# A change to a kernel

A Trainium2 kernel in raw Bass. Each change is traced through the code before it is run; then its result is given, and at the end why.

## The inputs

From the reference program:

~~~python
D_MODEL = 1024
BATCH = 1
SEQ = 2048
DEPTH = 1
DEC_BATCH = 8
DEC_SEQ = 1
PAST_LEN = 2048
PAGE_SIZE = 128
HEAD_DIM = 64
N_HEADS = 8
D_ATT = N_HEADS * HEAD_DIM
D_CONV = D_MODEL - D_ATT
D_MIX = D_ATT + D_CONV
DILATED_CFGS = ((128, 1), (512, 4), (2048, 16))
WIN_MAX = max(w for w, _ in DILATED_CFGS)
ATT_BLK = 128
CONV_W = 31
NUM_BUCKETS = 32
MAX_DISTANCE = WIN_MAX
N_GROUPS = 4
EXPERTS_PER_GROUP = 8
N_EXPERTS = N_GROUPS * EXPERTS_PER_GROUP
TOP_K = 2
D_EXPERT = 512
EXPERT_BLK = 128
EPS = 1e-6
NEG_INF = -1e30
D_IN = 3 * D_ATT + 2 * D_CONV
kernel_name = 'hybrid_dilated_attn_conformer_conv_hmoe_step'
_drawn_inputs = setup_inputs
def setup_inputs(seed: int = 0) -> dict:
    key = jax.random.key(seed)
    ks = jax.random.split(key, 26)
    nrm = lambda k, s, sc: jax.random.normal(k, s, jnp.float32) * sc
    D = D_MODEL
    return {
        'x_prompt': nrm(ks[0], (BATCH, SEQ, D), 1.0),
        'x_sample': nrm(ks[1], (DEC_BATCH, DEC_SEQ, D), 1.0),
        'cache_k': nrm(ks[2], (DEPTH, DEC_BATCH, WIN_MAX, N_HEADS, HEAD_DIM), 1.0),
        'cache_v': nrm(ks[3], (DEPTH, DEC_BATCH, WIN_MAX, N_HEADS, HEAD_DIM), 1.0),
        'state_conv': nrm(ks[4], (DEPTH, DEC_BATCH, CONV_W - 1, D_CONV), 0.5),
        'c_prompt': nrm(ks[5], (BATCH, D), 1.0),
        'c_sample': nrm(ks[6], (DEC_BATCH, D), 1.0),
        'rel_bias': nrm(ks[7], (NUM_BUCKETS, N_HEADS), 0.1),
        'w_ada': nrm(ks[8], (DEPTH, D, 6 * D), 0.5 * D ** -0.5),
        'b_ada': nrm(ks[9], (DEPTH, 6 * D), 0.01),
        'g_norm1': 1.0 + nrm(ks[10], (DEPTH, D), 0.01),
        'w_in': nrm(ks[11], (DEPTH, D, D_IN), D ** -0.5),
        'conv_w': nrm(ks[12], (DEPTH, CONV_W, D_CONV), CONV_W ** -0.5),
        'conv_b': nrm(ks[13], (DEPTH, D_CONV), 0.01),
        'ln_g': 1.0 + nrm(ks[14], (DEPTH, D_CONV), 0.01),
        'ln_b': nrm(ks[15], (DEPTH, D_CONV), 0.01),
        'w_out': nrm(ks[16], (DEPTH, D_MIX, D), D_MIX ** -0.5),
        'g_norm2': 1.0 + nrm(ks[17], (DEPTH, D), 0.01),
        'w_router_group': nrm(ks[18], (DEPTH, D, N_GROUPS), D ** -0.5),
        'b_router_group': nrm(ks[19], (DEPTH, N_GROUPS), 0.01),
        'w_router_expert': nrm(ks[20], (DEPTH, D, N_EXPERTS), D ** -0.5),
        'b_router_expert': nrm(ks[21], (DEPTH, N_EXPERTS), 0.01),
        'w_expert_gate': nrm(ks[22], (DEPTH, N_EXPERTS, D, D_EXPERT), D ** -0.5),
        'w_expert_up': nrm(ks[23], (DEPTH, N_EXPERTS, D, D_EXPERT), D ** -0.5),
        'w_expert_down': nrm(ks[24], (DEPTH, N_EXPERTS, D_EXPERT, D), D_EXPERT ** -0.5),
        'g_final': 1.0 + nrm(ks[25], (D,), 0.01),
    }
def setup_inputs(seed=0):
    import zlib
    import numpy as np
    out = dict(_drawn_inputs(seed))
    spreads = {}
    factors = {'rel_bias': 8.0,
     'b_ada': 3.798,
     'g_norm1': 5.799,
     'conv_b': 8.0,
     'ln_g': 8.0,
     'ln_b': 8.0,
     'g_norm2': 7.69,
     'b_router_group': 8.0,
     'b_router_expert': 15.304,
     'g_final': 32.063}
    for name, (base, spread) in spreads.items():
        noise = np.random.default_rng([zlib.crc32(name.encode()), seed]).standard_normal(out[name].shape)
        drawn = base * np.exp(spread * noise) if base else spread * noise
        out[name] = jnp.asarray(drawn.astype(out[name].dtype))
    for name, factor in factors.items():
        out[name] = (out[name] * factor).astype(out[name].dtype)
    return out
~~~

## The kernel

This version passes the check below. Parts that the changes do not touch are left out, as marked.

~~~python
from contextlib import ExitStack
import math
import numpy as np
import concourse.bass as bass
import concourse.mybir as mybir
from concourse.alu_op_type import AluOpType as ALU
F32 = mybir.dt.float32
F32R = mybir.dt.float32r
I32 = mybir.dt.int32
U32 = mybir.dt.uint32
ACT = mybir.ActivationFunctionType
AX = mybir.AxisListType
ds = bass.ds
P = 128
SEQ = 2048
DEC = 8
D = 1024
KD = D // P
HEADS = 8
DH = 64
DATT = HEADS * DH
DCONV = D - DATT
KC = DCONV // P
# ... lines 24 to 36 left out
TILES = SEQ // P
ALLT = TILES + 1
ROWS = SEQ + DEC
# ... lines 40 to 50 left out
def constant_columns():
# ... lines 52 to 59 left out
    row = np.arange(P)
    parts["batchsel"] = np.zeros((P, 2 * DEC))
    for g in range(2):
        parts["batchsel"][row, g * DEC + 4 * g + row // 32] = 1.0
# ... lines 64 to 75 left out
    for b, dil in enumerate(DILATIONS):
# ... lines 77 to 84 left out
    for b, dil in enumerate(DILATIONS):
# ... lines 86 to 92 left out
    for r in row:
# ... lines 94 to 99 left out
    for name, a in parts.items():
        at[name] = (n, a.shape[1])
        cols.append(np.asarray(a, np.float32))
        n += a.shape[1]
    return at, np.ascontiguousarray(np.concatenate(cols, axis=1))
def decoder_step(nc, t, const_at, stop_after=99):
    with ExitStack() as whole:
        def persistent(name, shape, dt=F32):
            return whole.enter_context(nc.sbuf_tensor(name, shape, dt))
        K = persistent("K", [P, const_at["band"][0]])
        def const(name, rows=P):
            n, w = const_at[name]
            return K[0:rows, n:n + w]
        scratch = {
            "mod": nc.dram_tensor("mod_rows", [DEC + 1, 6 * D], F32).ap(),
            "q": nc.dram_tensor("q_rows", [SEQ, DATT], F32).ap(),
            "conv": nc.dram_tensor("conv_cols", [DCONV, SEQ], F32).ap(),
            "dec": nc.dram_tensor("decode_rows", [4, DEC, DATT], F32).ap(),
            "vec": nc.dram_tensor("band_vectors", [HEADS, 3 * VEC], F32).ap(),
            "band": nc.dram_tensor("band_rows", [3, P, HEADS, VEC], F32).ap(),
            "num": nc.dram_tensor("branch_rows", [3, SEQ, DATT], F32).ap(),
            "stat": nc.dram_tensor("branch_stats", [3, SEQ, 2 * HEADS], F32).ap(),
            "new": nc.dram_tensor("newest_scores", [2, DEC * HEADS], F32).ap(),
            "mix": nc.dram_tensor("decode_mix", [DEC, D], F32).ap(),
            "x2": nc.dram_tensor("x2_rows", [ROWS, D], F32).ap(),
            "h2": nc.dram_tensor("h2_rows", [ROWS, D], F32).ap(),
            "slot": nc.dram_tensor("slot_tokens", [NEXP * CAP, 1], I32).ap(),
            "y": nc.dram_tensor("expert_rows", [MAXBLK * P, D], F32).ap(),
        }
        state = {
            "decbias": persistent("decbias", [DEC * HEADS, 3 * P + 3]),
            "ct": persistent("CT", [P, KD, 32]),
        }
        setup_and_projection(nc, t, scratch, const, K, const_at, state)
        with ExitStack() as both:
            for name, shape in (("dec_k", [P, DEC, 3, DATT]), ("dec_v", [P, DEC, 3, DATT]), ("dec_q", [P, DEC, DATT])):
                state[name] = both.enter_context(nc.sbuf_tensor(name, shape, F32))
            lasting = stage_semaphores(nc, both)
            state["dec_in"] = [lasting(f"dec_{x}_in") for x in "qkv"]
            if stop_after >= 2:
                prompt_attention(nc, t, scratch, const, state)
            if stop_after >= 3:
                decode_mixers(nc, t, scratch, const, const_at, state)
        if stop_after >= 4:
            state["token"] = persistent("token", [P, ALLT], I32)
            for name in ("rank", "expert", "weight"):
                state[name] = persistent(name, [P, ALLT, 2])
# ... lines 147 to 153 stand in the diff
        if stop_after >= 6:
            combine_and_normalise(nc, t, scratch, const, state)
        return scratch
def stage_semaphores(nc, ctx):
    mine = []
    def sem(name):
        mine.append(nc.alloc_semaphore(name))
        return mine[-1]
    def give_back():
        nc.clear_and_free_semaphores(mine)
        nc.all_engine_barrier()
    ctx.callback(give_back)
    return sem
# ... lines 167 to 170 left out
    first = max(s for s in starts if s <= tile)
    later = [s for s in starts if s > tile]
    return first, (later[0] if later else TILES) - 1
def setup_and_projection(nc, t, dr, const, K, const_at, state):
# ... lines 175 to 180 left out
    DECT = TILES
    with ExitStack() as ctx:
        def sb(name, shape, dt=F32):
            return ctx.enter_context(nc.sbuf_tensor(name, shape, dt))
        def ps(name, shape):
            return ctx.enter_context(nc.psum_tensor(name, shape, F32))
        sem = stage_semaphores(nc, ctx)
        WH, WL = (sb(x, [P, CHUNKS, KD, 512], F32R) for x in ("WIN_H", "WIN_L"))
        X, H, GS, SIG = sb("X", [P, D]), sb("H", [P, D]), sb("GS", [P, 2 * D]), sb("SIG", [P, DCONV])
# ... lines 190 to 192 left out
        SSQ, MS, RSTD = sb("SSQ", [P, 1]), sb("MS", [P, 1]), sb("RSTD", [P, 1])
        SHIFT, GAIN = GS[:, 0:D], GS[:, D:]
# ... lines 195 to 199 left out
        CN, SG, CW = H[0:32], X[0:32], GS[0:TAPS + 1, 0:DCONV]
# ... lines 201 to 219 left out
        x_in, ssq_ready, ms_ready, rstd_ready, h_half, h_ready = sem("x_in"), sem("ssq_ready"), sem("ms_ready"), sem("rstd_ready"), sem("h_half"), sem("h_ready")
# ... lines 221 to 244 left out
        with nc.Block() as block:
            @block.sync
            def _(sp):
                sp.dma_start(K[:], t["constants"][:, 0:early]).then_inc(ident_in, 16)
                sp.dma_start(CN[0:DEC], t["c_sample"]).then_inc(c_in, 16)
                sp.dma_start(CN[DEC:32], t["c_prompt"].to_broadcast([32 - DEC, D])).then_inc(c_in, 16)
                w_ada = t["w_ada"][0].rearrange("(k p) n -> p k n", p=P)
                w_in = t["w_in"][0].rearrange("(k p) n -> p k n", p=P)
                for s in range(ADA + 4 * CHUNKS):
                    if s == 5:
                        sp.wait_ge(silu_ready, 1)
                        sp.dma_start(X[:], t["x_prompt"][0, 0:P, :]).then_inc(x_in, 16)
# ... lines 257 to 284 left out
                for i in range(TILES):
                    sp.wait_ge(h_ready, i + 1)
                    if i + 1 < TILES:
                        sp.dma_start(X[:], t["x_prompt"][0, (i + 1) * P:(i + 2) * P, :]).then_inc(x_in, 16)
                    else:
                        sp.dma_start(X[0:DEC], t["x_sample"][:, 0, :]).then_inc(x_in, 16)
                        for n, dst in enumerate((SHIFT, GAIN)):
                            sp.dma_start(dst[0:DEC], dr["mod"][0:DEC, n * D:(n + 1) * D]).then_inc(dmods_in, 16)
# ... lines 293 to 314 left out
            def _(pool):
# ... lines 316 to 321 left out
                for q in range(4):
                    pool.dma_start(G1Q[q * 32:q * 32 + 32], gains[q].to_broadcast([32, 2, P])).then_inc(g_in, 16)
# ... lines 324 to 334 left out
                for i in range(ALLT):
                    pool.wait_ge(ssq_ready, i + 1)
                    pool.tensor_tensor(MS[:], SSQ[:], const("eps"), ALU.add).then_inc(ms_ready, 1)
                    pool.wait_ge(ms_ready, i + 1)
                    pool.tensor_tensor(RSTD[:], MS[:], const("neghalf"), ALU.pow).then_inc(rstd_ready, 1)
# ... lines 340 to 364 left out
            def _(act):
                bias = t["b_ada"][0:1, 0:FIRST * 512].rearrange("o (n q c) -> q o n c", q=4, c=P)
                for q in range(4):
                    act.dma_start(BA[q * 32:q * 32 + 32], bias[q].to_broadcast([32, FIRST, P])).then_inc(b_in, 16)
# ... lines 369 to 383 left out
                def squares(tile, rows):
                    act.wait_ge(x_in, tile * 16 + 16)
                    if tile == 0:
                        act.wait_ge(vec_out, 32)
                    nc.scalar.activation(H[0:rows], X[0:rows], ACT.Square, scale=D ** -0.5, accum_out=SSQ[0:rows]).then_inc(ssq_ready, 1)
# ... lines 389 to 468 left out
            def _(dve):
# ... lines 470 to 472 left out
                nc.vector.tensor_copy(RBX.rearrange("p (a b) -> p a b", a=DEC), RB[0:BUCKETS + 1, None, :].to_broadcast([BUCKETS + 1, DEC, HEADS])).then_inc(rbx_ready, 1)
                dve.wait_ge(b_in, 16 * 4)
                dve.wait_ge(g_in, 16 * 4)
                for n in range(FIRST):
# ... lines 477 to 479 left out
                    if n < FIRST // 2:
                        dve.sem_inc(mod_ready, 1)
# ... lines 482 to 489 left out
                def modulated(tile, rows):
                    dve.wait_ge(rstd_ready, tile + 1)
                    if tile == DECT:
                        dve.wait_ge(dmods_in, 32)
                    nc.vector.scalar_tensor_tensor(out=H[0:rows], in0=X[0:rows], scalar=RSTD[0:rows], in1=GAIN[0:rows], op0=ALU.mult, op1=ALU.mult).then_inc(h_half, 1)
# ... lines 495 to 555 left out
            def _(pe):
# ... lines 557 to 642 left out
def prompt_attention(nc, t, dr, const, state):
# ... lines 644 to 674 left out
        for first, last in ((0, 0), (1, 2), (3, 3), (4, 7), (8, 8), (9, 10), (11, 11)):
# ... lines 676 to 685 left out
    with ExitStack() as ctx:
        def sb(name, shape, dt=F32):
            return ctx.enter_context(nc.sbuf_tensor(name, shape, dt))
        def ps(name, shape):
            return ctx.enter_context(nc.psum_tensor(name, shape, F32))
        sem = stage_semaphores(nc, ctx)
# ... lines 692 to 700 left out
        ML = [sb(f"ML{n}", [P, 2 * HEADS]) for n in range(4)]
# ... lines 702 to 717 left out
        with nc.Block() as block:
            @block.sync
            def _(sp):
# ... lines 721 to 774 left out
            def _(pool):
                def store(g, b, r, first):
                    q = g.q
                    pool.wait_ge(nm_ready, g.count(0, 2, 2))
                    pool.wait_ge(exp_done, g.count(0, 2, 2))
                    pool.dma_start(dilated(dr["stat"][b], DILATIONS[b], r, first, P), ML[q][:]).then_inc(ml_out[q], 16)
                    pool.wait_ge(o_taken, g.count(0, 1, 1))
                    pool.dma_start(dilated(dr["num"][b], DILATIONS[b], r, first, P), O[q % 2][:]).then_inc(o_out[q % 2], 16)
# ... lines 783 to 796 left out
            def _(dve):
# ... lines 798 to 835 left out
            def _(act):
# ... lines 837 to 854 left out
                def exponentials(g):
                    w = keys(g.at) * P
                    for hh in range(2):
# ... lines 858 to 863 left out
                        for h in range(HH):
                            head = hh * HH + h
                            ins = nc.scalar.activation(PR[hh][:, h, 0:w], SBX[hh][:, h, 0:w], ACT.Exp, bias=NM[:, head:head + 1], scale=1.0,
                                                       accum_out=ML[g.q][:, HEADS + head:HEADS + head + 1])
                        ins.then_inc(exp_done, 1)
                def ahead(g):
# ... lines 870 to 896 left out
            def _(pe):
# ... lines 898 to 1019 left out
def decode_mixers(nc, t, dr, const, const_at, state):
# ... lines 1021 to 1025 left out
    with ExitStack() as ctx:
        def sb(name, shape, dt=F32):
            return ctx.enter_context(nc.sbuf_tensor(name, shape, dt))
        def ps(name, shape):
            return ctx.enter_context(nc.psum_tensor(name, shape, F32))
        sem = stage_semaphores(nc, ctx)
# ... lines 1032 to 1038 left out
        ST, CWR = sb("ST", [4 * TS, 2, DCONV]), sb("CWR", [4 * TS, DCONV])
# ... lines 1040 to 1061 left out
        with nc.Block() as block:
            @block.sync
            def _(sp):
# ... lines 1065 to 1089 left out
            def _(pool):
# ... lines 1091 to 1097 left out
                pool.tensor_tensor(VE[:], MV[:, 1:2], const("eps", DEC), ALU.add).then_inc(rs_ready, 1)
                pool.wait_ge(rs_ready, 1)
                pool.tensor_tensor(RS[:], VE[:], const("neghalf", DEC), ALU.pow).then_inc(rs_ready, 1)
            @block.scalar
            def _(act):
# ... lines 1103 to 1123 left out
            def _(dve):
# ... lines 1125 to 1193 left out
            def _(pe):
# ... lines 1195 to 1240 left out
def output_projection_and_routing(nc, t, dr, const, const_at, state):
# ... lines 1242 to 1253 left out
    def rows_of(tile):
        return DEC if isinstance(tile, int) and tile == TILES else P
    def which_of(tile):
        return 1 if isinstance(tile, int) and tile == TILES else 0
    with ExitStack() as ctx:
        def sb(name, shape, dt=F32):
            return ctx.enter_context(nc.sbuf_tensor(name, shape, dt))
        def ps(name, shape):
            return ctx.enter_context(nc.psum_tensor(name, shape, F32))
        sem = stage_semaphores(nc, ctx)
        NR = GROUPS + NEXP
        WO = sb("WO", [P, KD, D])
        GATE, GAIN, SHIFT, G2 = sb("GATE2", [P, 2, D]), sb("GAIN2", [P, 2, D]), sb("SHIFT2", [P, 2, D]), sb("G2", [P, D])
        LNG, LNB, WR, BR = sb("LNG", [P, DCONV]), sb("LNB", [P, DCONV]), sb("WR", [P, KD, NR]), sb("BR", [P, NR])
        NB, ST, CC, X = sb("NB", [P, 3, DATT]), sb("STAT", [P, 3, 2 * HEADS]), sb("CC", [P, KC, P]), sb("X3", [P, D])
# ... lines 1269 to 1271 left out
        X2, SQ, SSQ, MS, RSTD, H2, H2T = sb("X2", [P, D]), sb("SQ3", [P, D]), sb("SSQ3", [P, 1]), sb("MS3", [P, 1]), sb("RSTD3", [P, 1]), sb("H2", [P, D]), sb("H2T", [P, KD, P])
        LOG, G8, GM, GI, GF, NG = sb("LOG", [P, NR]), sb("G8", [P, 8]), sb("GM", [P, 8]), sb("GI", [P, 8], U32), sb("GF", [P, 1]), sb("NG", [P, 1])
# ... lines 1274 to 1284 left out
        weights_in, mods_in, gain_ready, preset = sem("w3_in"), sem("mods3_in"), sem("gain3_ready"), sem("preset")
        br_in, cc_in, x_in = sem("br_in"), sem("cc_in"), sem("x3_in")
        astep, exp_b, att_ready, conv_turned, bn_done, ln_rs, y_norm, y_ready, th_ready, mix_ready = (
            sem("astep"), sem("exp_b"), sem("att_ready"), sem("conv_turned"), sem("bn_done"), sem("ln_rs"), sem("y_norm"), sem("y_ready"), sem("th3_ready"), sem("mix3_ready"))
        mix_turned, mt_ready, proj_done, x2_half, x2_ready, ssq_ready, rstd_half, rstd_ready, h2_half, h2_ready = (
# ... lines 1290 to 1296 left out
        DECT = TILES
        with nc.Block() as block:
            @block.sync
            def _(sp):
                for n, (dst, part) in enumerate(((GATE, 2), (GAIN, 4), (SHIFT, 3))):
                    sp.dma_start(dst[:, 0], dr["mod"][DEC:DEC + 1, part * D:(part + 1) * D].to_broadcast([P, D])).then_inc(mods_in, 16)
                    sp.dma_start(dst[0:DEC, 1], dr["mod"][0:DEC, part * D:(part + 1) * D]).then_inc(mods_in, 16)
                sp.dma_start(G2[:], t["g_norm2"].to_broadcast([P, D])).then_inc(mods_in, 16)
                sp.dma_start(LNG[:], t["ln_g"].to_broadcast([P, DCONV])).then_inc(mods_in, 16)
                sp.dma_start(LNB[:], t["ln_b"].to_broadcast([P, DCONV])).then_inc(mods_in, 16)
                sp.dma_start(BR[:, 0:GROUPS], t["b_router_group"].to_broadcast([P, GROUPS])).then_inc(mods_in, 16)
                sp.dma_start(BR[:, GROUPS:], t["b_router_expert"].to_broadcast([P, NEXP])).then_inc(mods_in, 16)
                def load(i, row):
                    if not isinstance(i, int):
                        sp.sem_inc(loading, 1)
                    sp.dma_start(NB[:], dr["num"].rearrange("b s c -> s b c")[ds(row, P)]).then_inc(br_in, 16)
                    sp.dma_start(ST[:], dr["stat"].rearrange("b s c -> s b c")[ds(row, P)]).then_inc(br_in, 16)
                    sp.dma_start(CC[:], dr["conv"].rearrange("(c p) s -> p c s", p=P)[:, :, ds(row, P)]).then_inc(cc_in, 16)
                def round_(i):
                    row, behind, ahead = ((i * P, (i - 1) * P, (i + 2) * P) if isinstance(i, int) else
# ... lines 1317 to 1321 left out
                    if there(i - 1):
                        sp.wait_ge(x2_ready, i)
                        n = rows_of(i - 1)
                        sp.dma_start(dr["x2"][ds(behind, n)], X2[0:n]).then_inc(x2_out, 16)
                    if there(i):
                        n = rows_of(i)
                        src = t["x_sample"][:, 0] if n == DEC else t["x_prompt"][0, ds(row, P)]
                        sp.dma_start(X[0:n], src).then_inc(x_in, 16)
# ... lines 1330 to 1333 left out
                    if there(i - 1):
                        sp.wait_ge(h2_ready, i)
                        n = rows_of(i - 1)
                        sp.dma_start(dr["h2"][ds(behind, n)], H2[0:n]).then_inc(h2_out, 16)
# ... lines 1338 to 1344 left out
                sp.wait_ge(x2_out, 16 * ALLT + 16)
                sp.wait_ge(h2_out, 16 * ALLT + 16)
            @block.gpsimd
            def _(pool):
                pool.iota(state["token"][:], [[P, ALLT]], base=0, channel_multiplier=1).then_inc(preset, 1)
# ... lines 1350 to 1352 left out
                def normalise(i):
                    pool.wait_ge(bn_done, i * 2 + 2)
                    pool.tensor_tensor(VE[:], MV[:, 1:2], const("eps"), ALU.add).then_inc(ln_rs, 1)
                    pool.wait_ge(ln_rs, i * 2 + 1)
                    pool.tensor_tensor(RS[:], VE[:], const("neghalf"), ALU.pow).then_inc(ln_rs, 1)
# ... lines 1358 to 1361 left out
                def scale(i):
                    pool.wait_ge(ssq_ready, i + 1)
                    pool.tensor_tensor(MS[:], SSQ[:], const("eps"), ALU.add).then_inc(rstd_half, 1)
                    pool.wait_ge(rstd_half, i + 1)
                    pool.tensor_tensor(RSTD[:], MS[:], const("neghalf"), ALU.pow).then_inc(rstd_ready, 1)
                def place(i, rows):
                    pool.tensor_copy(TOK[:], state["token"][:, ds(i, 1)]).then_inc(tok_ready, 1)
                    pool.wait_ge(tok_ready, i + 1)
                    pool.wait_ge(slot_ready, i + 1)
                    pool.sem_inc(placing, 1)
# ... lines 1372 to 1375 left out
                    pool.sem_inc(slot_free, 1)
                pool.wait_ge(mods_in, 16 * 11)
                def round_(i):
                    if there(i - 1):
                        n = rows_of(i - 1)
                        pool.wait_ge(x2_half, i)
                        pool.wait_ge(x_in, i * 16)
                        pool.tensor_tensor(X2[0:n], X2[0:n], X[0:n], ALU.add).then_inc(x2_ready, 1)
# ... lines 1384 to 1391 left out
                    if isinstance(i, int) and 0 <= i < 3:
# ... lines 1393 to 1395 left out
                        pool.dma_start(dr["y"][first:first + rows].rearrange("(b p) d -> p b d", p=P),
                                       NOROWS[:, None, :].to_broadcast([P, rows // P, D])).then_inc(norows_out, 16)
                rounds(pool, round_)
                pool.wait_ge(slot_out, 16 * 2 * ALLT)
# ... lines 1400 to 1402 left out
            def _(act):
# ... lines 1404 to 1406 left out
                def swish(i):
                    act.wait_ge(y_ready, i + 1)
                    nc.scalar.activation(TH[:], Y[:], ACT.Tanh, scale=0.5).then_inc(th_ready, 1)
# ... lines 1410 to 1413 left out
                def squares(i, rows):
                    act.wait_ge(x2_ready, i + 1)
                    nc.scalar.activation(SQ[0:rows], X2[0:rows], ACT.Square, scale=D ** -0.5, accum_out=SSQ[0:rows]).then_inc(ssq_ready, 1)
# ... lines 1417 to 1419 left out
                def route_exps(i):
                    act.wait_ge(gmax_ready, i + 1)
                    nc.scalar.activation(GE[:], LOG[:, 0:GROUPS], ACT.Exp, bias=NG[:], scale=1.0, accum_out=ZG[:]).then_inc(group_exp, 1)
                    act.wait_ge(gap_ready, i + 1)
                    nc.scalar.activation(EV[:], DV[:], ACT.Exp).then_inc(gap_exp, 1)
                act.sem_inc(x2_out, 16)
                act.sem_inc(h2_out, 16)
                act.sem_inc(slot_free, 1)
# ... lines 1428 to 1442 left out
            def _(dve):
                def stt(out, in0, scalar, in1, op0, op1):
                    return nc.vector.scalar_tensor_tensor(out=out, in0=in0, scalar=scalar, in1=in1, op0=op0, op1=op1)
                def mix(i):
                    dve.wait_ge(br_in, i * 32 + 32)
                    nc.vector.tensor_reduce(BM[:], ST[:, :, 0:HEADS].rearrange("p b h -> p h b"), AX.X, ALU.max).then_inc(astep, 1)
                    dve.wait_ge(astep, i * 5 + 1)
                    nc.vector.tensor_tensor(BE[:], ST[:, :, 0:HEADS], BM[:, None, :].to_broadcast([P, 3, HEADS]), ALU.subtract).then_inc(astep, 1)
# ... lines 1451 to 1458 left out
                    nc.vector.tensor_reduce(BD[:], BT[:].rearrange("p b h -> p h b"), AX.X, ALU.add).then_inc(astep, 1)
# ... lines 1460 to 1464 left out
                    nc.vector.tensor_tensor(BT[:], BW[:], BRC[:, None, :].to_broadcast([P, 3, HEADS]), ALU.mult).then_inc(att_half, 1)
                    dve.wait_ge(att_half, i * 3 + 1)
                    nb = NB[:].rearrange("p b (h e) -> p (b h) e", e=DH)
                    nc.vector.tensor_tensor(nb, nb, BT[:].rearrange("p b h -> p (b h)")[:, :, None].to_broadcast([P, 3 * HEADS, DH]), ALU.mult).then_inc(att_half, 1)
# ... lines 1469 to 1474 left out
                def gated(i, rows, which):
# ... lines 1476 to 1478 left out
                    nc.vector.tensor_tensor(X2[0:rows], OP[0:rows], GATE[0:rows, which], ALU.mult).then_inc(x2_half, 1)
                def norm(i, rows, which):
                    dve.wait_ge(rstd_ready, i + 1)
                    dve.wait_ge(h2_out, i * 16 + 16)
                    wait(dve, h2_turned, i)
                    stt(H2[0:rows], X2[0:rows], RSTD[0:rows], GAIN[0:rows, which], ALU.mult, ALU.mult).then_inc(h2_half, 1)
# ... lines 1485 to 1510 left out
                def choose(i):
                    nc.vector.tensor_copy(I2[:], I8[:, 0:2]).then_inc(cstep, 1)
                    dve.wait_ge(cstep, i * 5 + 1)
                    stt(EID[:], GF[:].to_broadcast([P, 2]), float(PER), I2[:], ALU.mult, ALU.add).then_inc(cstep, 1)
                    dve.wait_ge(cstep, i * 5 + 2)
                    nc.vector.tensor_tensor(OH[:], const("iota")[:, None, :].to_broadcast([P, 2, NEXP]), EID[:, :, None].to_broadcast([P, 2, NEXP]), ALU.is_equal).then_inc(cstep, 1)
# ... lines 1517 to 1525 left out
                    nc.vector.tensor_copy(state["weight"][:, ds(i, 1)] if not isinstance(i, int) else state["weight"][:, i:i + 1], W1[:, None, :]).then_inc(w_done, 1)
                    nc.vector.tensor_copy(state["expert"][:, ds(i, 1)] if not isinstance(i, int) else state["expert"][:, i:i + 1], EID[:, None, :]).then_inc(w_done, 1)
                def rank(i, rows):
                    dve.wait_ge(rank_done, i + 1)
                    nc.vector.tensor_tensor(CNT[0:rows], CNT[0:rows], A[0:rows], ALU.add).then_inc(counted, 1)
                    nc.vector.tensor_tensor(RSEL[:], OH[:], RP[:, None, :].to_broadcast([P, 2, NEXP]), ALU.mult).then_inc(kstep, 1)
                    dve.wait_ge(kstep, i * 3 + 1)
                    nc.vector.tensor_reduce(R2[:], RSEL[:], AX.X, ALU.add).then_inc(kstep, 1)
                    dve.wait_ge(kstep, i * 3 + 2)
                    nc.vector.tensor_copy(state["rank"][:, ds(i, 1)] if not isinstance(i, int) else state["rank"][:, i:i + 1], R2[:, None, :]).then_inc(kstep, 1)
# ... lines 1536 to 1538 left out
                dve.wait_ge(mods_in, 16 * 11)
# ... lines 1540 to 1562 left out
            def _(pe):
# ... lines 1564 to 1570 left out
                def turn_mix(i, dec=False):
                    if dec:
                        pe.wait_ge(cc_in, 16 * ALLT)
# ... lines 1574 to 1604 left out
                    nc.tensor.matmul(RP[:], const("before", rows), A[0:rows], start=True, stop=False)
                    nc.tensor.matmul(RP[:], const("ones"), CNT[:], start=False, stop=True).then_inc(rank_done, 1)
                def round_(i):
# ... lines 1608 to 1619 left out
                    if there(i - 2):
                        ranks(i - 2, rows_of(i - 2))
                rounds(pe, round_)
                pe.wait_ge(counted, ALLT)
                pe.wait_ge(kstep, ALLT * 3)
                nc.tensor.matmul(NP_[:], const("ones"), CNT[:], start=True, stop=True).then_inc(count_psum, 1)
def experts(nc, t, dr, const, state):
    with ExitStack() as ctx:
        def sb(name, shape, dt=F32):
            return ctx.enter_context(nc.sbuf_tensor(name, shape, dt))
        def ps(name, shape):
            return ctx.enter_context(nc.psum_tensor(name, shape, F32))
        sem = stage_semaphores(nc, ctx)
        W1, W3, W2 = sb("W1E", [P, KD, DEXP]), sb("W3E", [P, KD, DEXP]), sb("W2E", [P, KF, D])
        fetching = sem("fetching")
# ... lines 1635 to 1643 left out
        idx_in, x_in = sem("idx_in"), sem("xg_in")
# ... lines 1645 to 1649 left out
        SEL, BASE = sb("SEL", [P, ALLT * 2, NEXP]), sb("BASE", [P, ALLT * 2])
        step, table_ready = sem("table_step"), sem("table_ready")
        def tables(dve):
# ... lines 1653 to 1657 left out
            then(nc.vector.tensor_tensor(CMP[:], state["count"][:, :, None].to_broadcast([P, NEXP, 16]),
                                         const("thresholds")[:, None, :].to_broadcast([P, NEXP, 16]), ALU.is_gt))
            then(nc.vector.tensor_reduce(NBLK[:], CMP[:], AX.X, ALU.add))
            then(nc.vector.tensor_scalar(NBLK[:], NBLK[:], 1.0, None, ALU.add))
            then(nc.vector.tensor_tensor(LOW[:], state["lower"][:].rearrange("p (a b) -> p a b", b=NEXP), NBLK[:, None, :].to_broadcast([P, NEXP, NEXP]), ALU.mult))
            then(nc.vector.tensor_reduce(START[:], LOW[:], AX.X, ALU.add))
# ... lines 1664 to 1667 left out
        def destinations(dve):
# ... lines 1669 to 1674 left out
            then(nc.vector.tensor_tensor(SEL[:], const("iota")[:, None, :].to_broadcast([P, ALLT * 2, NEXP]),
                                         expert[:, :, None].to_broadcast([P, ALLT * 2, NEXP]), ALU.is_equal))
            then(nc.vector.tensor_tensor(SEL[:], SEL[:], START[:, None, :].to_broadcast([P, ALLT * 2, NEXP]), ALU.mult))
            then(nc.vector.tensor_reduce(BASE[:], SEL[:], AX.X, ALU.add))
            then(nc.vector.scalar_tensor_tensor(out=state["dest"][:].rearrange("p t n -> p (t n)"), in0=BASE[:], scalar=float(P),
                                                in1=state["rank"][:].rearrange("p t n -> p (t n)"), op0=ALU.mult, op1=ALU.add))
        def bounds(engine, e):
            first = engine.value_load(table[0:1, ds(e, 1)], min_val=0, max_val=MAXBLK)
            end = engine.value_load(table[0:1, ds(e + NEXP, 1)], min_val=1, max_val=MAXBLK)
            return first, end
        def first_and_last(engine, e):
            first, end = bounds(engine, e)
            return first, engine.snap(end - 1)
        raw = [w[:].rearrange("p k n -> p (k n)") for w in (W1, W3, W2)]
        come = (w1_in, w3_in, w2_in)
        with nc.Block() as block:
            @block.sync
            def _(sp):
                w1, w3 = (t[n][0].rearrange("e (k p) f -> e p k f", p=P) for n in ("w_expert_gate", "w_expert_up"))
                w2 = t["w_expert_down"][0].rearrange("e (k p) d -> e p k d", p=P)
                weights = ((W1, w1, w1_in), (W3, w3, w3_in), (W2, w2, w2_in))
                def half_of(ap, half):
                    k = ap.shape[1] // 2
                    return ap[:, half * k:half * k + k]
                for dst, src, come in weights:
                    for half in range(2):
                        sp.dma_start(half_of(dst[:], half), half_of(src[0], half)).then_inc(come[half], 16)
                with sp.Fori(1, NEXP) as e:
                    split = sp.snap(e * 2)
                    for n, (dst, src, come) in enumerate(weights):
# ... lines 1705 to 1710 stand in the diff
                    pool.wait_ge(x_turned, b + 1)
                    pool.sem_inc(fetching, 1)
                    pool.indirect_dma_start(XG[:], None, dr["h2"], bass.IndirectOffsetOnAxis(ap=IDX[:].bitcast(U32), axis=0)).then_inc(x_in, 16)
                pool.dma_start(IDX[:], dr["slot"][0:P, :]).then_inc(idx_in, 16)
                pool.wait_ge(idx_in, 16)
                gather(0)
                pool.wait_ge(x_in, 16)
                pool.wait_ge(table_ready, 1)
                def fetch(e, first, b):
                    slot = nc.s_assert_within(pool.snap(e * CAP + (b - first) * P), 0, NEXP * CAP - P,
                                              skip_runtime_bounds_check_because="an expert's blocks stay inside its CAP slots")
                    pool.dma_start(IDX[:], dr["slot"][ds(slot, P), :]).then_inc(idx_in, 16)
                    pool.wait_ge(idx_in, b * 16 + 16)
                    gather(b)
                    pool.wait_ge(x_in, b * 16 + 16)
                end = bounds(pool, 0)[1]
                with pool.If(end > 1):
                    with pool.Fori(1, end) as b:
                        fetch(0, 0, b)
                with pool.Fori(1, NEXP) as e:
                    first, end = bounds(pool, e)
                    with pool.Fori(first, end) as b:
                        fetch(e, first, b)
# ... lines 1734 to 1736 left out
            def _(act):
                act.sem_inc(y_out, 16)
                act.sem_inc(y_taken, 2)
                act.sem_inc(gh_ready, 2)
# ... lines 1741 to 1745 left out
                def upper(n, e):
                    for half in range(2):
                        act.wait_ge(come[n][half], e * 16 + 16)
# ... lines 1749 to 1754 left out
                def block_(b, split):
                    row = act.snap(b * P)
# ... lines 1757 to 1769 left out
                    act.dma_start(dr["y"][ds(row, P)], Y[:]).then_inc(y_out, 16)
                    split(2)
                with act.Fori(0, NEXP - 1) as e:
                    first, last = first_and_last(act, e)
                    with act.If(last > first):
                        with act.Fori(first, last) as b:
# ... lines 1776 to 1778 left out
                with act.Fori(first, end) as b:
                    block_(b, lambda n: None)
                act.wait_ge(y_out, blocks * 16 + 16)
                act.sem_inc(y_taken, 1)
            @block.vector
            def _(dve):
# ... lines 1785 to 1811 left out
                with dve.Fori(0, NEXP - 1) as e:
                    first, last = first_and_last(dve, e)
                    with dve.If(last > first):
                        with dve.Fori(first, last) as b:
# ... lines 1816 to 1818 left out
                with dve.Fori(first, end) as b:
                    block_(b, lambda n: None)
            @block.tensor
            def _(pe):
                for s, n in ((x_turned, 1), (a_done, 1), (b_done, 1), (g_turned, 2), (y_done, 2)):
                    pe.sem_inc(s, n)
# ... lines 1825 to 1843 left out
                pe.wait_ge(x_in, 16)
                turn_x(range(KD)).then_inc(x_turned, 1)
                with pe.Fori(0, NEXP) as e:
                    first, end = bounds(pe, e)
                    with pe.Fori(first, end) as b:
# ... lines 1849 to 1860 left out
                        pe.wait_ge(x_in, b * 16 + 32)
# ... lines 1862 to 1870 left out
                        into_rows(0, GH, HI, (0, 1), first=True)
                        into_rows(1, GH, HI, (0, 1), first=True)
                        pe.wait_ge(gh_ready, b * 2 + 4)
                        into_rows(0, GH, HI, (2, 3))
                        into_rows(1, GH, HI, (2, 3))
                        pe.wait_ge(gl_ready, b * 2 + 2)
                        for half in range(2):
                            into_rows(half, GL, HI, range(KF))
                        pe.wait_ge(lo_ready[2], e * 2 + 2)
                        for half in range(2):
                            into_rows(half, GH, LO, range(KF), last=True).then_inc(y_done, 1)
def combine_and_normalise(nc, t, dr, const, state):
    with ExitStack() as ctx:
# ... lines 1884 to 2001 stand in the diff
    "new_k_sample": (1, DEC, WIN, HEADS, DH), "new_v_sample": (1, DEC, WIN, HEADS, DH), "new_conv_sample": (1, DEC, TAPS - 1, DCONV),
}
FLAT = {
    "y_prompt": "a s d -> (a s) d", "y_sample": "b a d -> (b a) d",
    "new_k_prompt": "a b s h e -> (a b s) (h e)", "new_v_prompt": "a b s h e -> (a b s) (h e)", "new_conv_prompt": "a b s c -> (a b s) c",
    "new_k_sample": "a b s h e -> (a b) (s h e)", "new_v_sample": "a b s h e -> (a b) (s h e)", "new_conv_sample": "a b s c -> (a b) (s c)",
    "cache_k": "a b s h e -> (a b) (s h e)", "cache_v": "a b s h e -> (a b) (s h e)", "state_conv": "a b s c -> (a b) (s c)",
}
def layout(nc, inputs):
    arrays, t, outs = {}, {}, {}
    given = {name: np.ascontiguousarray(a) for name, a in inputs.items()}
    given["constants"] = constant_columns()[1]
    given["g_final"] = given["g_final"].reshape(1, D)
    for name, a in given.items():
        arrays[f"in_{name}"] = a
        ap = nc.dram_tensor(f"in_{name}", a.shape, mybir.dt.from_np(a.dtype), kind="ExternalInput").ap()
        t[name] = ap.rearrange(FLAT[name]) if name in FLAT else ap
    for name, shape in OUTPUTS.items():
        outs[name] = f"out_{name}"
        t[name] = nc.dram_tensor(outs[name], shape, F32, kind="ExternalOutput").ap().rearrange(FLAT[name])
# ... lines 2022 to 2030 left out
~~~

## The check

Each version is built for the chip and then run in the instruction-level simulator with its race detector on. The run must end, and the outputs must be finite and agree with the reference within bounds. A version can fail by a data race, a semaphore race, a deadlock, NaN or inf, wrong values, a read of memory that it has not written, or a refusal by the build. The simulator fills memory that was never written with NaN and refuses most reads of bytes that still belong to an earlier tile.

## Change 1, to the kernel above

~~~diff
--- before.py
+++ after.py
@@ -147,7 +147,12 @@
             state["count"] = persistent("count", [P, NEXP])
             state["lower"] = persistent("lower", [P, NEXP * NEXP])
             output_projection_and_routing(nc, t, scratch, const, const_at, state)
+        late = whole.enter_context(ExitStack())
         if stop_after >= 5:
+            for name, shape in (("gate6", [P, 2, D]), ("gf6", [P, D])):
+                state[name] = persistent(name, shape)
+            lasting = stage_semaphores(nc, late)
+            state["mods6_in"] = lasting("mods6_in")
             state["blocks"] = persistent("blocks", [P, 2 * NEXP], I32)
             state["dest"] = persistent("dest", [P, ALLT, 2], U32)
             experts(nc, t, scratch, const, state)
@@ -1705,6 +1710,9 @@
                         for half in range(2):
                             sp.wait_ge(lo_ready[n], sp.snap(split - 1) if half == 0 else split)
                             sp.dma_start(half_of(dst[:], half), half_of(src[ds(e, 1)].rearrange("a p k f -> (a p) k f"), half)).then_inc(come[half], 16)
+                sp.dma_start(state["gate6"][:, 0], dr["mod"][DEC:DEC + 1, 5 * D:].to_broadcast([P, D])).then_inc(state["mods6_in"], 16)
+                sp.dma_start(state["gate6"][0:DEC, 1], dr["mod"][0:DEC, 5 * D:]).then_inc(state["mods6_in"], 16)
+                sp.dma_start(state["gf6"][:], t["g_final"].to_broadcast([P, D])).then_inc(state["mods6_in"], 16)
             @block.gpsimd
             def _(pool):
                 def gather(b):
@@ -1884,118 +1892,108 @@
         def sb(name, shape, dt=F32):
             return ctx.enter_context(nc.sbuf_tensor(name, shape, dt))
         sem = stage_semaphores(nc, ctx)
-        GATE, GF = sb("GATE6", [P, 2, D]), sb("GF6", [P, D])
-        X, Y1, Y2, V, OUT, SQ = (sb("X6", [P, 2, D]), sb("Y16", [P, 2, D]), sb("Y26", [P, 2, D]), sb("V6", [P, 2, D]), sb("OUT6", [P, 2, D]), sb("SQ6", [P, D]))
-        SSQ, MS, RSTD, DST = sb("SSQ6", [P, 2]), sb("MS6", [P, 2]), sb("RSTD6", [P, 2]), sb("DST6", [P, 2, 2], U32)
-        fetching = sem("fetching6")
-        mods_in = sem("mods6_in")
-        x_in, y1_in, y2_in, out_out = ([sem(f"{n}6_{p}") for p in range(2)] for n in ("x_in", "y1_in", "y2_in", "out_out"))
-        dst_ready, first_scaled, both_added, gated, sum_ready, ssq_ready, rstd_half, rstd_ready, out_ready = (
-            sem("dst_ready"), sem("first_scaled"), sem("both_added"), sem("gated"), sem("sum_ready"), sem("ssq6"), sem("rstd6_half"), sem("rstd6"), sem("out6"))
         DECT = TILES
-        PAIRS = TILES // 2
-        def weight(tile, n, rows):
-            return state["weight"][0:rows, ds(tile, 1), n:n + 1].rearrange("p a n -> p (a n)")
+        ORDER = [DECT] + list(range(TILES))
+        DEEP, OUTS = 4, 3
+        GATE, GF, mods_in = state["gate6"], state["gf6"], state["mods6_in"]
+        X, x_in = sb("X6", [P, DEEP, D]), [sem(f"x_in6_{p}") for p in range(DEEP)]
+        Y1, Y2, V, OUT, SQ = sb("Y16", [P, DEEP, D]), sb("Y26", [P, DEEP, D]), sb("V6", [P, OUTS, D]), sb("OUT6", [P, OUTS, D]), sb("SQ6", [P, D])
+        SSQ, MS, RSTD = sb("SSQ6", [P, 2]), sb("MS6", [P, 2]), sb("RSTD6", [P, 2])
+        y1_in, y2_in = ([sem(f"{n}6_{p}") for p in range(DEEP)] for n in ("y1_in", "y2_in"))
+        out_out = [sem(f"out_out6_{p}") for p in range(OUTS)]
+        first_scaled, both_added, gated, sum_ready, ssq_ready, rstd_half, rstd_ready, out_ready = (
+            sem("first_scaled"), sem("both_added"), sem("gated"), sem("sum_ready"), sem("ssq6"), sem("rstd6_half"), sem("rstd6"), sem("out6"))
+        def rows_of(n):
+            return DEC if ORDER[n] == DECT else P
+        def weight(n, which):
+            return state["weight"][0:rows_of(n), ORDER[n], which:which + 1]
         with nc.Block() as block:
             @block.sync
             def _(sp):
-                for p in range(2):
-                    sp.dma_start(X[:, p], dr["x2"][p * P:(p + 1) * P]).then_inc(x_in[p], 16)
-                sp.dma_start(GATE[:, 0], dr["mod"][DEC:DEC + 1, 5 * D:].to_broadcast([P, D])).then_inc(mods_in, 16)
-                sp.dma_start(GATE[0:DEC, 1], dr["mod"][0:DEC, 5 * D:]).then_inc(mods_in, 16)
-                sp.dma_start(GF[:], t["g_final"].to_broadcast([P, D])).then_inc(mods_in, 16)
-                with sp.Fori(0, PAIRS - 1) as i:
-                    for p in range(2):
-                        row, ahead = sp.snap((i * 2 + p) * P), sp.snap((i * 2 + p + 2) * P)
-                        sp.wait_ge(sum_ready, i * 2 + p + 1)
-                        sp.dma_start(X[:, p], dr["x2"][ds(ahead, P)]).then_inc(x_in[p], 16)
-                        sp.wait_ge(out_ready, i * 2 + p + 3)
-                        sp.dma_start(t["y_prompt"][ds(row, P)], OUT[:, p]).then_inc(out_out[p], 16)
-                sp.wait_ge(sum_ready, TILES - 1)
-                sp.dma_start(X[0:DEC, 0], dr["x2"][SEQ:]).then_inc(x_in[0], 16)
-                for p in range(2):
-                    sp.wait_ge(out_ready, TILES + 1 + p)
-                    sp.dma_start(t["y_prompt"][SEQ - (2 - p) * P:SEQ - (1 - p) * P], OUT[:, p]).then_inc(out_out[p], 16)
-                sp.wait_ge(out_ready, ALLT + 2)
-                sp.dma_start(t["y_sample"], OUT[0:DEC, 0]).then_inc(out_out[0], 16)
-                sp.wait_ge(out_out[0], 16 * (PAIRS + 1) + 16)
-                sp.wait_ge(out_out[1], 16 * PAIRS + 16)
+                def store(n):
+                    sp.wait_ge(out_ready, n + 1)
+                    dst = t["y_sample"] if ORDER[n] == DECT else t["y_prompt"][ORDER[n] * P:ORDER[n] * P + P]
+                    sp.dma_start(dst, OUT[0:rows_of(n), n % OUTS]).then_inc(out_out[n % OUTS], 16)
+                def load(n):
+                    rows = dr["x2"][ORDER[n] * P:ORDER[n] * P + rows_of(n)]
+                    sp.dma_start(X[0:rows_of(n), n % DEEP], rows).then_inc(x_in[n % DEEP], 16)
+                for n in range(DEEP):
+                    load(n)
+                for n in range(ALLT):
+                    if n + DEEP < ALLT:
+                        sp.wait_ge(sum_ready, n + 1)
+                        load(n + DEEP)
+                    if n:
+                        store(n - 1)
+                store(ALLT - 1)
+                for p in range(OUTS):
+                    sp.wait_ge(out_out[p], 16 * len(range(p, ALLT, OUTS)))
             @block.gpsimd
             def _(pool):
-                def fetch(p, tile, rows):
-                    pool.tensor_copy(DST[:, p], state["dest"][:, ds(tile, 1)].rearrange("p a n -> p (a n)")).then_inc(dst_ready, 1)
-                    pool.wait_ge(dst_ready, tile + 1)
-                    pool.sem_inc(fetching, 1)
-                    for n, (y, come) in enumerate(((Y1, y1_in), (Y2, y2_in))):
-                        pool.indirect_dma_start(y[0:rows, p], None, dr["y"], bass.IndirectOffsetOnAxis(ap=DST[0:rows, p, n:n + 1], axis=0)).then_inc(come[p], 16)
-                def scale(p, tile):
-                    pool.wait_ge(ssq_ready, tile + 1)
+                def fetch(n):
+                    if n >= DEEP:
+                        pool.wait_ge(both_added, n + 1 - DEEP)
+                    for which, (y, come) in enumerate(((Y1, y1_in), (Y2, y2_in))):
+                        rows = state["dest"][0:rows_of(n), ORDER[n], which:which + 1]
+                        pool.indirect_dma_start(y[0:rows_of(n), n % DEEP], None, dr["y"], bass.IndirectOffsetOnAxis(ap=rows, axis=0)).then_inc(come[n % DEEP], 16)
+                for n in range(DEEP):
+                    fetch(n)
+                for n in range(ALLT):
+                    if n + DEEP < ALLT:
+                        fetch(n + DEEP)
+                    p = n % 2
+                    pool.wait_ge(ssq_ready, n + 1)
                     pool.tensor_tensor(MS[:, p:p + 1], SSQ[:, p:p + 1], const("eps"), ALU.add).then_inc(rstd_half, 1)
-                    pool.wait_ge(rstd_half, tile + 1)
+                    pool.wait_ge(rstd_half, n + 1)
                     pool.tensor_tensor(RSTD[:, p:p + 1], MS[:, p:p + 1], const("neghalf"), ALU.pow).then_inc(rstd_ready, 1)
-                fetch(0, 0, P)
-                fetch(1, 1, P)
-                with pool.Fori(0, PAIRS - 1) as i:
-                    for p in range(2):
-                        pool.wait_ge(both_added, i * 2 + p + 1)
-                        fetch(p, i * 2 + p + 2, P)
-                        scale(p, i * 2 + p)
-                pool.wait_ge(both_added, TILES - 1)
-                fetch(0, DECT, DEC)
-                for tile in range(TILES - 2, ALLT):
-                    scale(tile % 2, tile)
             @block.scalar
             def _(act):
-                for p in range(2):
-                    act.sem_inc(out_out[p], 16)
-                def first(i, p, tile, rows):
-                    act.wait_ge(y1_in[p], i * 16 + 16)
-                    act.wait_ge(out_ready, tile + 1)
-                    nc.scalar.activation(V[0:rows, p], Y1[0:rows, p], ACT.Copy, scale=weight(tile, 0, rows)).then_inc(first_scaled, 1)
-                def squares(p, tile, rows):
-                    act.wait_ge(sum_ready, tile + 1)
-                    nc.scalar.activation(SQ[0:rows], V[0:rows, p], ACT.Square, scale=D ** -0.5, accum_out=SSQ[0:rows, p:p + 1]).then_inc(ssq_ready, 1)
-                first(0, 0, 0, P)
-                with act.Fori(0, PAIRS - 1) as i:
-                    first(i, 1, i * 2 + 1, P)
-                    squares(0, i * 2, P)
-                    first(i + 1, 0, i * 2 + 2, P)
-                    squares(1, i * 2 + 1, P)
-                first(PAIRS - 1, 1, TILES - 1, P)
-                squares(0, TILES - 2, P)
-                first(PAIRS, 0, DECT, DEC)
-                squares(1, TILES - 1, P)
-                act.wait_ge(ssq_ready, TILES)
-                squares(0, DECT, DEC)
+                def first(n):
+                    act.wait_ge(y1_in[n % DEEP], n // DEEP * 16 + 16)
+                    if n >= OUTS:
+                        act.wait_ge(out_ready, n + 1 - OUTS)
+                    r = rows_of(n)
+                    nc.scalar.activation(V[0:r, n % OUTS], Y1[0:r, n % DEEP], ACT.Copy, scale=weight(n, 0)).then_inc(first_scaled, 1)
+                def squares(n):
+                    act.wait_ge(sum_ready, n + 1)
+                    if n:
+                        act.wait_ge(ssq_ready, n)
+                    if n > 1:
+                        act.wait_ge(rstd_half, n - 1)
+                    r, p = rows_of(n), n % 2
+                    nc.scalar.activation(SQ[0:r], V[0:r, n % OUTS], ACT.Square, scale=D ** -0.5, accum_out=SSQ[0:r, p:p + 1]).then_inc(ssq_ready, 1)
+                first(0)
+                first(1)
+                for n in range(ALLT):
+                    if n + 2 < ALLT:
+                        first(n + 2)
+                    squares(n)
             @block.vector
             def _(dve):
-                dve.sem_inc(out_ready, 2)
-                def add(i, p, tile, rows, which):
-                    v = V[0:rows, p]
-                    dve.wait_ge(first_scaled, tile + 1)
-                    dve.wait_ge(y2_in[p], i * 16 + 16)
-                    nc.vector.scalar_tensor_tensor(out=v, in0=Y2[0:rows, p], scalar=weight(tile, 1, rows), in1=v, op0=ALU.mult, op1=ALU.add).then_inc(both_added, 1)
-                    dve.wait_ge(both_added, tile + 1)
-                    nc.vector.tensor_tensor(v, v, GATE[0:rows, which], ALU.mult).then_inc(gated, 1)
-                    dve.wait_ge(gated, tile + 1)
-                    dve.wait_ge(x_in[p], i * 16 + 16)
-                    nc.vector.tensor_tensor(v, v, X[0:rows, p], ALU.add).then_inc(sum_ready, 1)
-                def finish(i, p, tile, rows):
-                    dve.wait_ge(rstd_ready, tile + 1)
-                    dve.wait_ge(out_out[p], i * 16 + 16)
-                    nc.vector.scalar_tensor_tensor(out=OUT[0:rows, p], in0=V[0:rows, p], scalar=RSTD[0:rows, p:p + 1], in1=GF[0:rows], op0=ALU.mult, op1=ALU.mult).then_inc(out_ready, 1)
+                def add(n):
+                    r, which = rows_of(n), int(ORDER[n] == DECT)
+                    v = V[0:r, n % OUTS]
+                    dve.wait_ge(first_scaled, n + 1)
+                    dve.wait_ge(y2_in[n % DEEP], n // DEEP * 16 + 16)
+                    nc.vector.scalar_tensor_tensor(out=v, in0=Y2[0:r, n % DEEP], scalar=weight(n, 1), in1=v, op0=ALU.mult, op1=ALU.add).then_inc(both_added, 1)
+                    dve.wait_ge(both_added, n + 1)
+                    nc.vector.tensor_tensor(v, v, GATE[0:r, which], ALU.mult).then_inc(gated, 1)
+                    dve.wait_ge(gated, n + 1)
+                    dve.wait_ge(x_in[n % DEEP], n // DEEP * 16 + 16)
+                    nc.vector.tensor_tensor(v, v, X[0:r, n % DEEP], ALU.add).then_inc(sum_ready, 1)
+                def finish(n):
+                    r = rows_of(n)
+                    dve.wait_ge(rstd_ready, n + 1)
+                    if n >= OUTS:
+                        dve.wait_ge(out_out[n % OUTS], n // OUTS * 16)
+                    nc.vector.scalar_tensor_tensor(out=OUT[0:r, n % OUTS], in0=V[0:r, n % OUTS], scalar=RSTD[0:r, n % 2:n % 2 + 1], in1=GF[0:r],
+                                                   op0=ALU.mult, op1=ALU.mult).then_inc(out_ready, 1)
                 dve.wait_ge(mods_in, 48)
-                add(0, 0, 0, P, 0)
-                with dve.Fori(0, PAIRS - 1) as i:
-                    add(i, 1, i * 2 + 1, P, 0)
-                    finish(i, 0, i * 2, P)
-                    add(i + 1, 0, i * 2 + 2, P, 0)
-                    finish(i, 1, i * 2 + 1, P)
-                add(PAIRS - 1, 1, TILES - 1, P, 0)
-                finish(PAIRS - 1, 0, TILES - 2, P)
-                add(PAIRS, 0, DECT, DEC, 1)
-                finish(PAIRS - 1, 1, TILES - 1, P)
-                finish(PAIRS, 0, DECT, DEC)
+                add(0)
+                for n in range(ALLT):
+                    if n + 1 < ALLT:
+                        add(n + 1)
+                    finish(n)
 OUTPUTS = {
     "y_prompt": (1, SEQ, D), "y_sample": (DEC, 1, D),
     "new_k_prompt": (1, 1, WIN, HEADS, DH), "new_v_prompt": (1, 1, WIN, HEADS, DH), "new_conv_prompt": (1, 1, TAPS - 1, DCONV),
~~~

### Trace

1. Hunks in order.
- Hunk 1: an ExitStack `late` inside `whole`; persistent `gate6` [P, 2, D] (8 KiB per partition) and `gf6` [P, D] (4 KiB); semaphore `mods6_in`.
- Hunk 2: three DMAs at the end of the sync stream of `experts`, each adding 16 to `mods6_in`.
- Hunk 3: `combine_and_normalise` rewritten as a static loop over n in 0..16 with `ORDER = [DECT] + list(range(TILES))`. X, Y1, Y2 have 4 slots; V, OUT have 3; SSQ, MS, RSTD have 2 columns. The `DST` copy, the `fetching` and `dst_ready` increments and the semaphore presets go.

2. Lifetimes. `late` is entered before gate6, so on unwinding gate6 and gf6 are released first, then `give_back` clears `mods6_in` and runs a barrier. `dve.wait_ge(mods_in, 48)` is met by exactly three DMAs of 16 (3 × 16 = 48), and no partial value is waited on. The clear comes after the combine block that contains that wait.

3. Contents of gate6 and gf6. `gate6[:, 0]` covers all rows, and `gate6[0:DEC, 1]` covers 8. `add` reads `GATE[0:r, which]` with which = 1 only when r = 8, so rows 8..127 of plane 1 are never read. `gf6` is filled on 128 rows. `dr["mod"]` was already read in the routing stage, and nothing printed after that writes it. These bytes are persistent, so no expert tensor overlaps them.

4. Space. Combine's own large buffers come to X 16 + Y1 16 + Y2 16 + V 12 + OUT 12 + SQ 4 = 76 KiB, plus 12 persistent, against about 208 usable: room enough. `experts` grows by 12 KiB, but its HI/LO and other buffers are left out, so that total cannot be formed. A small doubt remains.

5. Input counts. Slot 0 of Y1 takes n = 0, 4, 8, 12, 16: five DMAs, 80 in all. `first(16)` waits for 16//4*16+16 = 80; `first(4)` waits for 32. X and Y2 use the same formula. Can two DMAs be in flight on one semaphore? `fetch(4)` waits for both_added ≥ 1, and that addition waited for first_scaled ≥ 1 (so y1_in[0] ≥ 16 and Y1 has been read) and for y2_in[0] ≥ 16. `load(4)` waits for sum_ready ≥ 1, after the read of X. The DMA page's rule of one semaphore per in-flight slot is kept.

6. Output counts. finish(3) waits for out_out[0] ≥ 16, which is store 0. finish(16) waits for out_out[1] ≥ 80, which is stores 1, 4, 7, 10, 13. The final waits are 6, 6 and 5 stores: 96, 96, 80. Store n+3 goes out only after finish(n+3), which waited for store n. Counts agree.

7. Deadlock by hand. ACT: first0, first1, first2, squares0, first3 (out_ready ≥ 1), squares1, first4 (out_ready ≥ 2). DVE: add0, add1, finish0, add2, finish1, add3. finish0 needs rstd_ready 1, from squares0, which is ahead of first3. finish1 needs squares1, which follows first3, which needs only finish0. SP: load4 after sum_ready 1, load5, store0, load6, store1; finish4 needs store1, issued after sum_ready 3, already past. Middle trip n = 8: first10 needs finish7, which needs squares7, issued earlier. Last: squares16 needs add16, which needs first16, which needs finish13. No cycle is found.

8. Reuse. V slot: first(n) waits for out_ready ≥ n-2, so finish(n-3) has read V. SQ: squares(n) waits for ssq_ready ≥ n. SSQ column: squares(n) waits for rstd_half ≥ n-1, which is the MS addition of n-2. RSTD column: pow(n) follows squares(n), which follows add(n)'s sum_ready, and add(n) stands behind finish(n-2) in DVE's strict FIFO. MS: pow(n) stands behind Pool's wait for rstd_half ≥ n+1, and the addition of n+2 stands behind its wait for rstd_half ≥ n+2, an increment made by the addition of n+1, which was issued after pow(n). None of these opens a gap.

9. Indirect DMA. `state["dest"][0:rows_of(n), ORDER[n], which:which + 1]` is [rows, 1] U32, written by DVE in `experts` before that stage ends. The dropped `sem_inc(fetching, 1)` has no printed waiter in this function. Elsewhere `loading` is incremented only when `i` is not an int, which suggests it serves register-valued trips; here all values are static. Whether the builder wants it in a static program is not shown.

10. Row coverage with the new order. n = 0 is the decode tile, with rows_of(0) = 8. `squares(0)` writes `accum_out=SSQ[0:r, p:p + 1]`, that is SSQ[0:8, 0]. Pool then runs `pool.tensor_tensor(MS[:, p:p + 1], SSQ[:, p:p + 1], const("eps"), ALU.add)` with p = 0, reading SSQ[0:128, 0]. Who has written rows 8..127 of column 0? SSQ is fresh from `sb("SSQ6", [P, 2])` in this function, there is no memset, and no squares has run before n = 0. Column 1 is written by n = 1, and column 0 gets its full rows only at n = 2, which waits for rstd_half ≥ 1, after the read. In the earlier order tile 0 filled column 0 on 128 rows and the 8-row tile was last, so the full-height read found old but owned values. Now 120 rows are read before this tensor's first write to them, on every schedule.

11. What those bytes hold. SSQ6 lies in the region released by `experts`, so they are either an expert tensor's leftovers or NaN fill. Either way the read at n = 0 is of bytes SSQ6 does not yet own. A negative leftover raised to -0.5 would also give NaN in MS/RSTD rows 8..127. `finish(0)` reads only RSTD[0:8], and n = 2 rewrites column 0, so outputs would be untouched; the fault is the read itself.

12. Does the same hole appear elsewhere? V, Y1, Y2, X, OUT are all accessed on 0:r. RSTD and MS are written full height before being read. Only SSQ at n = 0 has it.

13. Weighing. Synchronisation and counts hold. The space in `experts` is a mild build doubt. The certain fault is Pool's full-height read of SSQ column 0 after an 8-row write, met at the first trip of the last stage. A simulator that refuses reads of unowned bytes should stop there; NaN from the same read ranks second.

Verdict before the run: it reads memory that it has not written, or goes out of bounds (chance of passing: 8 in 100).

### Result

The version read memory that it had not written, or went out of bounds.

~~~text
RuntimeError: Attempt to read data for sbuf tensor SSQ6 (id: 193) accessed memory that's potentially conflicting with
  - HI0 (line 1634, 
~~~

## Trying a fix

Step 10 found it: the message, cut after `(line 1634, `, names `SSQ6`, whose column 0 has only 8 rows written at n = 0; `HI0` is the released `experts` tensor underneath. Pool must work on `rows_of(n)` rows; no other printed place repeats the slip.

~~~diff
--- before.py
+++ after.py
@@ -1942,9 +1942,9 @@
                     if n + DEEP < ALLT:
                         fetch(n + DEEP)
-                    p = n % 2
+                    r, p = rows_of(n), n % 2
                     pool.wait_ge(ssq_ready, n + 1)
-                    pool.tensor_tensor(MS[:, p:p + 1], SSQ[:, p:p + 1], const("eps"), ALU.add).then_inc(rstd_half, 1)
+                    pool.tensor_tensor(MS[0:r, p:p + 1], SSQ[0:r, p:p + 1], const("eps", r), ALU.add).then_inc(rstd_half, 1)
                     pool.wait_ge(rstd_half, n + 1)
-                    pool.tensor_tensor(RSTD[:, p:p + 1], MS[:, p:p + 1], const("neghalf"), ALU.pow).then_inc(rstd_ready, 1)
+                    pool.tensor_tensor(RSTD[0:r, p:p + 1], MS[0:r, p:p + 1], const("neghalf", r), ALU.pow).then_inc(rstd_ready, 1)
             @block.scalar
             def _(act):
~~~

At n = 0 the addition and the power now touch rows 0 to 7, the rows that `squares(0)` wrote and `finish(0)` reads. Trip n = 2 fills column 0 on 128 rows before its own read. Counts and space stay as they were. The risk left is a fault behind the first: `RSTD` column reuse rests on `finish(n)` standing before `add(n + 2)` in VectorE's queue, without a direct wait. That order looks sufficient. Chance of passing: 86 in 100.

The patched version passed the check.

The run confirms that reading only the rows `squares(n)` wrote clears the refusal and that no second fault shows; the patched version was not run on a chip. The patch cures the fault and gives up no overlap and no part of the change. "Pool must work on `rows_of(n)` rows" is too strong: zeroing `SSQ` first, with a wait, would also give those rows a writer. The `RSTD` reuse does not rest on VectorE's queue alone in most trips: on ScalarE a `first` with a wait on `out_ready` stands ahead of `squares(n)`, and up to n = 15 that wait already covers `finish(n - 2)`. Only the reuse at n = 16 rests on the queue order.

## Why change 1 failed

The rule comes from the check: most reads of bytes that still belong to an earlier tile are refused, whether or not an output depends on the value read. Outside the reads that the check lets pass, the rows that an instruction reads therefore have to stay within the rows its own tensor has been given so far.

In the passing kernel tile 0 had 128 rows and the short tile came last, so the full-height read found sums already written.

On a chip (not run) only the checker's objection should remain. The extra lanes yield junk in MS and RSTD rows 8 to 127 of column 0, `finish(0)` reads `RSTD[0:r, n % 2:n % 2 + 1]` with r = 8, and n = 2 rewrites all 128 rows of that column before they are used.

The trace in hindsight. The forecast was right. Step 10 decided it, by asking which rows had a writer; step 11 foresaw leftovers of an expert tensor. Step 11 slips in one detail: `MS` holds the sum before the power, so a negative leftover would turn to NaN in `RSTD` only. The counts recompute: 80 for Y1 slot 0, final waits of 96, 96 and 80, and 76 KiB of buffers. Step 4 rested on left-out lines, since the `experts` total cannot be formed, and step 9 left `fetching` open. The simulator reached the read, so the build had found space, and the patched version, which keeps the new tensors and has no `fetching` increment in this function, settles both doubts for this check only.

To carry over. When a change moves a short tile to the front of a loop, compare the rows each instruction reads with the rows written so far in that buffer; a full-height read that was covered by an earlier full tile loses its cover unless something else writes those rows first.
